# A change to a kernel

A Trainium2 kernel in Tile. Each change is traced through the code before it is run; then its result is given, and at the end why.

## The inputs

From the reference program:

~~~python
D_MODEL = 1024
BATCH = 1
SEQ = 256
DEPTH = 2
N_MIXERS = 2
N_CONV_LAYERS = (DEPTH + 1) // 2
N_ATTN_LAYERS = DEPTH // 2
D_FF = 2816
CONV_WIDTH = 31
N_HEADS = 16
HEAD_DIM = D_MODEL // N_HEADS
D_ATTN = N_HEADS * HEAD_DIM
BLOCK_Q = 128
RMS_EPS = 1e-6
LN_EPS = 1e-5
kernel_name = "macaron_conv_stickbreaking_hybrid"
_first_inputs = setup_inputs
_narrow_inputs = setup_inputs
_drawn_inputs = setup_inputs
def setup_inputs(seed: int = 0) -> dict:
    key = jax.random.key(seed)
    ks = jax.random.split(key, 16)
    f32 = jnp.float32
    nrm = lambda k, shape, scale: jax.random.normal(k, shape, f32) * scale
    return {
        "x": jax.random.normal(ks[0], (BATCH, SEQ, D_MODEL), f32),
        "norm_g": 1.0 + nrm(ks[1], (DEPTH, 3, D_MODEL), 0.01),
        "final_g": 1.0 + nrm(ks[2], (D_MODEL,), 0.01),
        "ffn_w_in": nrm(ks[3], (DEPTH, 2, D_MODEL, 2 * D_FF), D_MODEL ** -0.5),
        "ffn_w_out": nrm(ks[4], (DEPTH, 2, D_FF, D_MODEL), D_FF ** -0.5),
        "conv_w_pw1": nrm(ks[5], (N_CONV_LAYERS, D_MODEL, 2 * D_MODEL), D_MODEL ** -0.5),
        "conv_b_pw1": nrm(ks[6], (N_CONV_LAYERS, 2 * D_MODEL), 0.01),
        "conv_w_dw": nrm(ks[7], (N_CONV_LAYERS, CONV_WIDTH, D_MODEL), CONV_WIDTH ** -0.5),
        "conv_b_dw": nrm(ks[8], (N_CONV_LAYERS, D_MODEL), 0.01),
        "conv_ln_g": 1.0 + nrm(ks[9], (N_CONV_LAYERS, D_MODEL), 0.01),
        "conv_ln_b": nrm(ks[10], (N_CONV_LAYERS, D_MODEL), 0.01),
        "conv_w_pw2": nrm(ks[11], (N_CONV_LAYERS, D_MODEL, D_MODEL), D_MODEL ** -0.5),
        "conv_b_pw2": nrm(ks[12], (N_CONV_LAYERS, D_MODEL), 0.01),
        "attn_w_qkv": nrm(ks[13], (N_ATTN_LAYERS, D_MODEL, 3 * D_ATTN), D_MODEL ** -0.5),
        "attn_w_o": nrm(ks[14], (N_ATTN_LAYERS, D_ATTN, D_MODEL), D_ATTN ** -0.5),
    }
def setup_inputs(seed=0):
    import zlib
    import numpy as np
    out = dict(_first_inputs(seed))
    spreads = {}
    factors = {'norm_g': 4.982,
     'final_g': 31.096,
     'conv_b_pw1': 8.0,
     'conv_b_dw': 14.248,
     'conv_ln_g': 38.644,
     'conv_ln_b': 40.73,
     'conv_b_pw2': 28.108}
    for name, (base, spread) in spreads.items():
        noise = np.random.default_rng([zlib.crc32(name.encode()), seed]).standard_normal(out[name].shape)
        drawn = base * np.exp(spread * noise) if base else spread * noise
        out[name] = __import__('jax').numpy.asarray(drawn.astype(out[name].dtype))
    for name, factor in factors.items():
        out[name] = (out[name] * factor).astype(out[name].dtype)
    return out
def setup_inputs(seed=0):
    out = dict(_narrow_inputs(seed))
    wider = {'final_g': 6.31, 'conv_ln_g': 5.26, 'conv_ln_b': 5.12, 'conv_b_pw2': 5.22}
    for name, times in wider.items():
        mean = out[name].mean()
        out[name] = (mean + times * (out[name] - mean)).astype(out[name].dtype)
    return out
def setup_inputs(seed=0):
    import zlib
    import numpy as np
    out = dict(_drawn_inputs(seed))
    spreads = {}
    factors = {}
    for name, (base, spread) in spreads.items():
        noise = np.random.default_rng([zlib.crc32(name.encode()), seed]).standard_normal(out[name].shape)
        drawn = base * np.exp(spread * noise) if base else spread * noise
        out[name] = __import__('jax').numpy.asarray(drawn.astype(out[name].dtype))
    for name, factor in factors.items():
        out[name] = (out[name] * factor).astype(out[name].dtype)
    return out
~~~

## The kernel

This version passes the check below.

~~~python
from contextlib import ExitStack
import concourse.bass as bass
import concourse.tile as tile
from concourse import mybir
from concourse.masks import make_identity
from concourse._compat import with_exitstack
F32 = mybir.dt.float32
F32R = mybir.dt.float32r
BF16 = mybir.dt.bfloat16
AF = mybir.ActivationFunctionType
ALU = mybir.AluOpType
P = 128
D = 1024
KD = D // P
T = 2
DFF = 2816
NJ = DFF // 256
TAPS = 31
HEADS = 16
NPAIR = HEADS // 2
RMS_EPS = 1e-6
LN_EPS = 1e-5
NEG = -1.0e30
PAD = 224
@with_exitstack
def trunk_kernel(
    ctx: ExitStack,
    tc: tile.TileContext,
    x, norm_g, final_g, ffn_w_in, ffn_w_out,
    conv_w_pw1, conv_b_pw1, conv_w_dw, conv_b_dw, conv_ln_g, conv_ln_b,
    conv_w_pw2, conv_b_pw2, attn_w_qkv, attn_w_o,
    out,
):
    nc = tc.nc
    first_pool = ctx.enter_context(tc.tile_pool(name="first_pool", bufs=1))
    ring = ctx.enter_context(tc.tile_pool(name="ring", bufs=6))
    operands = ctx.enter_context(tc.tile_pool(name="operands", bufs=1))
    rawp = ctx.enter_context(tc.tile_pool(name="rawp", bufs=3))
    acts = ctx.enter_context(tc.tile_pool(name="acts", bufs=1))
    const = ctx.enter_context(tc.tile_pool(name="const", bufs=1))
    wk = ctx.enter_context(tc.tile_pool(name="wk", bufs=2))
    ps_u = ctx.enter_context(tc.tile_pool(name="ps_u", bufs=2, space=bass.MemoryType.PSUM))
    ps_t = ctx.enter_context(tc.tile_pool(name="ps_t", bufs=2, space=bass.MemoryType.PSUM))
    ps_v = ctx.enter_context(tc.tile_pool(name="ps_v", bufs=1, space=bass.MemoryType.PSUM))
    xt = [acts.tile([P, D], F32, name=f"x{t}") for t in range(T)]
    xv = x[0].rearrange("(t p) d -> t p d", p=P)
    ov = out[0].rearrange("(t p) d -> t p d", p=P)
    nc.gpsimd.memset(first_pool.tile([P, PAD], F32, name="pad"), 0.0)
    xT = operands.tile([P, T, KD, 2, P], F32R, name="xT")
    NG, NV = 48, 16 + 8
    grow = const.tile([NG, P], F32, name="grow")
    nc.scalar.dma_start(grow, norm_g.rearrange("i j (k p) -> (i j k) p", p=P))
    for n in range(2):
        nc.sync.dma_start(xt[0][:, n * 512 : n * 512 + 512], xv[0][:, n * 512 : n * 512 + 512])
    ident = const.tile([P, P], F32, name="ident")
    make_identity(nc, ident)
    vrow = const.tile([NV, P], F32, name="vrow")
    gvec = const.tile([P, NG], F32, name="gvec")
    vec = const.tile([P, NV], F32, name="vec")
    def load_rows_T(dst, src, n):
        ps = ps_t.tile([P, 512], F32, tag="tr", name="pst_vec")
        nc.tensor.transpose(ps[:, :n], src, ident[:n, :n])
        nc.vector.tensor_copy(dst, ps[:, :n])
    load_rows_T(gvec, grow, NG)
    def load_vecs():
        r0 = 0
        for src in (
            conv_b_pw1.rearrange("i (k p) -> (i k) p", p=P),
            conv_b_dw.rearrange("i (k p) -> (i k) p", p=P),
        ):
            n = src.shape[0]
            load(vrow[r0 : r0 + n, :], src)
            r0 += n
        load_rows_T(vec, vrow, NV)
    B1, BD = 0, 16
    wq = const.tile([P, 32, 8], F32, name="wq")
    ind = const.tile([P, 32], F32, name="ind")
    nc.vector.tensor_reduce(ind, ident.rearrange("p (c i) -> p c i", i=4), axis=mybir.AxisListType.X, op=ALU.add)
    def load(dst, src):
        tc.keep_in_program_order(nc.sync.dma_start(dst, src))
    def load_conv_consts():
        load_vecs()
        for dst, src in ((fg, conv_ln_g), (lnb, conv_ln_b)):
            load(dst, src[0:1, :].broadcast_to([P, D]))
        for b in range(2):
            rows = wk.tile([P, 4, 32], F32, tag="sg", name="rows")
            nc.gpsimd.memset(rows, 0.0)
            cols = slice(512 * b, 512 * b + 512)
            for m in range(8):
                i = 0 if m else 1
                load(
                    rows[16 * m : 16 * m + 16, i:, :],
                    conv_w_dw[0, 4 * m + i - 1 : 4 * m + 3, cols].rearrange("i (g c) -> g i c", c=32),
                )
            rowc = wk.tile([P, 32, 4], F32, tag="rowc", name="rowc")
            nc.gpsimd.tensor_copy(rowc, rows.rearrange("p i c -> p c i"))
            ps = ps_t.tile([P, 512], F32, tag="tr", name="pst_wq")
            nc.tensor.transpose(ps[:, :P], rowc.rearrange("p c i -> p (c i)"), ident)
            nc.vector.tensor_copy(
                wq[:, 16 * b : 16 * b + 16, :], ps[:, :P].rearrange("p (m g) -> p g m", g=16)
            )
    half = const.tile([P, 1], F32, name="half")
    nc.gpsimd.memset(half, -0.5)
    warm = const.tile([P, 1], F32, name="warm")
    nc.scalar.activation(warm, half, AF.Sigmoid)
    fg = const.tile([P, D], F32, name="fg")
    lnb = const.tile([P, D], F32, name="lnb")
    maskn = const.tile([P, P], BF16, name="maskn")
    identb = const.tile([P, P], BF16, name="identb")
    uid = [0]
    def nm(s):
        uid[0] += 1
        return f"{s}_{uid[0]}"
    def split(hi, lo, src, eng=None, copy=nc.scalar.copy):
        copy(hi, src)
        (eng or nc.vector).tensor_tensor(lo, src, hi.bitcast(F32), op=ALU.subtract)
    lo_mix = [nc.vector, nc.gpsimd]
    def load_w(src, shape, eng=None, pieces=2, by_k=None):
        raw = rawp.tile([P, *shape], F32, tag="raw", name=nm("raw"))
        hi = ring.tile([P, *shape], F32R, tag="hi", name=nm("hi"))
        lo = ring.tile([P, *shape], F32R, tag="lo", name=nm("lo"))
        if by_k is not None:
            for a in range(shape[0]):
                nc.sync.dma_start(raw[:, a], by_k[:, a])
        else:
            for c, s in enumerate(src):
                nc.sync.dma_start(raw[:, :, c, :], s)
        step = shape[0] // pieces
        for a in range(0, shape[0], step):
            ks = slice(a, a + step)
            split(hi[:, ks], lo[:, ks], raw[:, ks], eng[(a // step) % len(eng)] if eng else None)
        return hi, lo
    def load_pairs(w, c0, c1, n, **kw):
        wv = w.rearrange("(k p) n -> p k n", p=P)
        return [
            load_w([wv[:, 4 * h : 4 * h + 4, c : c + n] for c in (c0, c1)], [4, 2, n], **kw) for h in range(2)
        ]
    def load_rows(w, k0, **kw):
        wv = w.rearrange("(k p) n -> p k n", p=P)
        hi, lo = load_w([wv[:, k0 : k0 + 2, :]], [2, 1, D], **kw)
        return hi[:, :, 0, :], lo[:, :, 0, :]
    def mm3(ps, lh, ll, rh, rl, start, stop):
        nc.tensor.matmul(ps, lh, rh, start=start, stop=False)
        nc.tensor.matmul(ps, lh, rl, start=False, stop=False)
        nc.tensor.matmul(ps, ll, rh, start=False, stop=stop)
    def rstd_of(ssum, scale, eps, name):
        v = wk.tile([P, 1], F32, tag="v1", bufs=4, name=nm("var"))
        nc.gpsimd.tensor_scalar(v, ssum, scale, eps, op0=ALU.mult, op1=ALU.add)
        r = wk.tile([P, 1], F32, tag=name, bufs=2, name=nm(name))
        nc.gpsimd.tensor_tensor(r, v, half, op=ALU.pow)
        return r
    def rms_stats(t):
        sq = wk.tile([P, D], F32, tag="sc4", name=nm("sq"))
        ss = wk.tile([P, 1], F32, tag="ss", bufs=4, name=nm("ss"))
        nc.scalar.activation(sq, xt[t], AF.Square, accum_out=ss)
        return rstd_of(ss, 1.0 / D, RMS_EPS, f"rstd{t}")
    def boundary(t, gi, copy=nc.scalar.copy):
        h, l = xT[:, t, :, 0, :], xT[:, t, :, 1, :]
        for q in range(2):
            ps = ps_t.tile([P, 4, P], F32, tag="tr", name=nm("ptr"))
            for i in range(4):
                k = 4 * q + i
                nc.tensor.transpose(ps[:, i, :], xt[t][:, k * P : (k + 1) * P], ident)
            xg = wk.tile([P, 4, P], F32, tag="B", bufs=4, name=nm("xg"))
            g = gvec[:, gi * 8 + 4 * q : gi * 8 + 4 * q + 4]
            nc.vector.tensor_tensor(xg, ps, g.unsqueeze(2).broadcast_to([P, 4, P]), op=ALU.mult)
            split(h[:, 4 * q : 4 * q + 4, :], l[:, 4 * q : 4 * q + 4, :], xg, copy=copy)
        return h, l, rms_stats(t)
    def u_mm(t, hT, units, n):
        ps = ps_u.tile([P, 512], F32, tag="u", name=nm("psu"))
        h, l, _ = hT
        for k in range(KD):
            wh, wl = units[k // 4]
            mm3(ps[:, :n], h[:, k, :], l[:, k, :], wh[:, k % 4], wl[:, k % 4], k == 0, k == KD - 1)
        return ps
    def u_cm(units):
        wts = [(h[:, k, :], l[:, k, :]) for h, l in units for k in range(h.shape[1])]
        ps = ps_u.tile([P, T, 2, P], F32, tag="u", name=nm("psc"))
        for k, (h, l) in enumerate(wts):
            last = k == KD - 1
            if not last:
                nc.tensor.matmul(ps, h, xT[:, :, k, :, :], start=k == 0, stop=False)
            nc.tensor.matmul(ps[:, :, 0, :], l, xT[:, :, k, 0, :], start=False, stop=False)
            if last:
                nc.tensor.matmul(ps, h, xT[:, :, k, :, :], start=False, stop=True)
        u = wk.tile([P, T, P], F32, tag="A", bufs=13, name=nm("u"))
        nc.scalar.copy(u, ps[:, :, 1, :])
        nc.vector.tensor_tensor(u, ps[:, :, 0, :], u, op=ALU.add)
        return u
    def row_rstd(hTs):
        pr = ps_t.tile([P, T, P], F32, tag="tr", name=nm("pr"))
        for t in range(T):
            rb = wk.tile([P, P], F32, tag="A", bufs=13, name=nm("rb"))
            nc.gpsimd.tensor_copy(rb, hTs[t][2].broadcast_to([P, P]))
            nc.tensor.transpose(pr[:, t, :], rb, ident)
        rrow = acts.tile([P, T, P], F32, tag="rrow", name=nm("rrow"))
        nc.vector.tensor_copy(rrow, pr)
        return rrow
    def ffn(i, f, gi, hTs, next_gi, first=None, hook=None, final=False):
        w_in, w_out = ffn_w_in[i, f], ffn_w_out[i, f]
        pv = [
            [ps_v.tile([P, 512], F32, tag=f"v{t}{n}", name=nm("psv")) for n in range(2)]
            for t in range(T)
        ]
        act, aT = {}, {}
        def U(t, j, units):
            rstd = hTs[t][2]
            ps = u_mm(t, hTs[t], units, 512)
            s = wk.tile([P, 256], F32, tag="A", bufs=13, name=nm("s"))
            nc.scalar.activation(s, ps[:, 0:256], AF.Sigmoid, scale=rstd)
            p = wk.tile([P, 256], F32, tag="A", bufs=13, name=nm("p"))
            nc.vector.scalar_tensor_tensor(p, ps[:, 0:256], rstd, s, op0=ALU.mult, op1=ALU.mult)
            a = wk.tile([P, 256], F32, tag="A", bufs=13, name=nm("a"))
            nc.vector.scalar_tensor_tensor(a, ps[:, 256:512], rstd, p, op0=ALU.mult, op1=ALU.mult)
            act[t, j] = a
        def A(t, j):
            a = act.pop((t, j))
            pt = ps_t.tile([P, 2, P], F32, tag="tr", name=nm("ptr"))
            for q in range(2):
                nc.tensor.transpose(pt[:, q, :], a[:, q * P : (q + 1) * P], ident)
            ah = operands.tile([P, 2, P], F32R, tag="H", bufs=4, name=nm("ah"))
            al = operands.tile([P, 2, P], F32R, tag="L", bufs=4, name=nm("al"))
            split(ah, al, pt)
            aT[t, j] = [ah[:, q, :] for q in range(2)], [al[:, q, :] for q in range(2)]
        def C(j, units, rrow):
            hs, ls = [], []
            for q in range(2):
                for c in range(2):
                    u = u_cm([w[:, :, c, q * P : (q + 1) * P] for w in unit] for unit in units)
                    if c == 0:
                        nc.vector.tensor_tensor(u, u, rrow, op=ALU.mult)
                        a = wk.tile([P, T, P], F32, tag="A", bufs=13, name=nm("s"))
                        nc.scalar.activation(a, u, AF.Sigmoid)
                        nc.vector.tensor_tensor(a, a, u, op=ALU.mult)
                        nc.gpsimd.tensor_tensor(a, a, rrow, op=ALU.mult)
                    else:
                        nc.vector.tensor_tensor(a, a, u, op=ALU.mult)
                ah = operands.tile([P, T, P], F32R, tag="H", bufs=4, name=nm("ah"))
                al = operands.tile([P, T, P], F32R, tag="L", bufs=4, name=nm("al"))
                split(ah, al, a)
                hs.append(ah)
                ls.append(al)
            for t in range(T):
                aT[t, j] = [h[:, t, :] for h in hs], [l[:, t, :] for l in ls]
        def V(t, j, unit, qs=(0, 1)):
            ah, al = aT[t, j]
            wh, wl = unit
            order = [(0, 0), (0, 1), (1, 0), (1, 1)]
            if j == NJ - 1:
                order = [(0, 0), (1, 0), (0, 1), (1, 1)]
            for q, n in order:
                if q not in qs:
                    continue
                ns = slice(n * 512, (n + 1) * 512)
                mm3(
                    pv[t][n], ah[q], al[q], wh[:, q, ns], wl[:, q, ns],
                    j == 0 and q == 0, j == NJ - 1 and q == 1,
                )
        def end(t):
            for n in range(2):
                ns = slice(n * 512, (n + 1) * 512)
                nc.vector.scalar_tensor_tensor(
                    xt[t][:, ns], pv[t][n], 0.5, xt[t][:, ns], op0=ALU.mult, op1=ALU.add
                )
            if final:
                sq = wk.tile([P, D], F32, tag="sc4", name=nm("sq"))
                ss = [wk.tile([P, 1], F32, tag="ss", bufs=4, name=nm("ss")) for _ in range(2)]
                for n in range(2):
                    ns = slice(n * 512, (n + 1) * 512)
                    nc.scalar.activation(sq[:, ns], xt[t][:, ns], AF.Square, accum_out=ss[n])
                    nc.vector.tensor_tensor(xt[t][:, ns], xt[t][:, ns], fg[:, ns], op=ALU.mult)
                s0 = wk.tile([P, 1], F32, tag="v1", bufs=4, name=nm("s0"))
                nc.gpsimd.tensor_scalar(s0, ss[0], 1.0 / D, RMS_EPS, op0=ALU.mult, op1=ALU.add)
                v = wk.tile([P, 1], F32, tag="v1", bufs=4, name=nm("var"))
                nc.gpsimd.tensor_scalar(v, ss[1], 1.0 / D, s0, op0=ALU.mult, op1=ALU.add)
                rstd = wk.tile([P, 1], F32, tag="rstd0", name=nm("rstd"))
                nc.gpsimd.tensor_tensor(rstd, v, half, op=ALU.pow)
                o = wk.tile([P, D], F32, tag="sc4", name=nm("o"))
                nc.vector.tensor_scalar(o[:, :512], xt[t][:, :512], rstd, None, op0=ALU.mult)
                nc.sync.dma_start(ov[t][:, :512], o[:, :512])
                nc.scalar.activation(o[:, 512:], xt[t][:, 512:], AF.Copy, scale=rstd)
                nc.scalar.dma_start(ov[t][:, 512:], o[:, 512:])
                return None
            return boundary(t, next_gi)
        outs = [None, None]
        prev = None
        for j in range(NJ):
            if j == 0 and first:
                units = first
            else:
                units = load_pairs(w_in, 256 * j, DFF + 256 * j, 256, pieces=2 if j else 4)
            vu = load_rows(w_out, 2 * j)
            if j == 1:
                rrow = row_rstd(hTs)
            if j == 0:
                for t in range(T):
                    U(t, j, units)
                for t in range(T):
                    A(t, j)
            else:
                C(j, units, rrow)
            if j == NJ - 1:
                V(0, j - 1, prev)
                V(1, j - 1, prev, (0,))
                V(0, j, vu)
                outs[0] = end(0)
                V(1, j - 1, prev, (1,))
                V(1, j, vu)
                outs[1] = end(1)
            elif j:
                for t in range(T):
                    V(t, j - 1, prev)
            prev = vu
            if j == 5 and hook:
                hook()
        return outs
    def conv(hTs, next_gi):
        H = TAPS
        SW = H - 3 + T * P
        acc = [
            operands.tile([P, T * P], F32, tag="HL"[k // 4], bufs=4, name=nm("acc")) for k in range(KD)
        ]
        up, sks, wbs, vunits = [], {}, [], []
        b2 = wk.tile([P, D], F32, tag="sc4", name="b2")
        nc.sync.dma_start(b2, conv_b_pw2[0:1, :].broadcast_to([P, D]))
        def U(t, ks, units):
            n = len(ks)
            ps = u_mm(t, hTs[t], units, 2 * n * P)
            vg = wk.tile([P, 2 * n, P], F32, tag="B", bufs=4, name=nm("vg"))
            nc.scalar.activation(vg, ps[:, : 2 * n * P], AF.Copy, scale=hTs[t][2])
            pt = ps_t.tile([P, 4, P], F32, tag="tr", name=nm("ptr"))
            for q in range(2 * n):
                nc.tensor.transpose(pt[:, q, :], vg[:, q, :], ident)
            for q, k in enumerate(ks):
                s = wk.tile([P, P], F32, tag="sg", name=nm("sg"))
                nc.scalar.activation(s, pt[:, n + q, :], AF.Sigmoid, bias=vec[:, B1 + 8 + k : B1 + 9 + k])
                nc.vector.scalar_tensor_tensor(
                    up[k][:, H + t * P : H + (t + 1) * P],
                    pt[:, q, :], vec[:, B1 + k : B1 + k + 1], s, op0=ALU.add, op1=ALU.mult,
                )
        def weights(e):
            wb = ring.tile([P, 2, 32, 32], F32, tag=("hi", "lo")[e % 2], name=nm("wb"))
            for i in range(2):
                k = 2 * e + i
                nc.gpsimd.tensor_tensor(
                    wb[:, i],
                    ind.unsqueeze(1).broadcast_to([P, 32, 32]),
                    wq[:, 4 * k : 4 * k + 4, :].rearrange("p g m -> p (g m)").unsqueeze(2)
                    .broadcast_to([P, 32, 32]),
                    op=ALU.mult,
                )
            wbs.append(wb)
        def shifted(k, a, b):
            if k not in sks:
                sks[k] = wk.tile([P, 4, SW], F32, tag="sk", bufs=4, name=nm("sk"))
            for g in range(4):
                v = up[k][32 * g : 32 * g + 32, a:b]
                nc.scalar.dma_start(
                    sks[k][:, g, a:b], bass.AP(tensor=v.tensor, offset=v.offset, ap=[v.ap[0], [1, 4], [1, b - a]])
                )
        def taps(k, tb, nt):
            wb, sk = wbs[k // 2][:, k % 2], sks[k]
            pc = ps_v.tile([P, nt * P], F32, tag=f"v{k % 2}1", name=nm("pc"))
            for m in range(8):
                for g in range(4):
                    c = 4 * m + tb * P
                    nc.tensor.matmul(
                        pc[32 * g : 32 * g + 32, :], wb[:, 8 * g + m, :], sk[:, g, c : c + nt * P],
                        start=m == 0, stop=m == 7,
                    )
            nc.scalar.activation(
                acc[k][:, tb * P : (tb + nt) * P], pc, AF.Identity, bias=vec[:, BD + k : BD + k + 1]
            )
        stats, pls = {}, {}
        def norm_in(t, q):
            if t not in stats:
                stats[t] = wk.tile([P, 2, 6], F32, tag="st", name=nm("st"))
            pl = ps_v.tile([P, 4, P], F32, tag=f"v{t}{q}", name=nm("pl"))
            for i in range(4):
                nc.tensor.transpose(pl[:, i, :], acc[4 * q + i][:, t * P : (t + 1) * P], ident)
            nc.vector.bn_stats(stats[t][:, q, :], pl.rearrange("p k c -> p (k c)"))
            pls[t, q] = pl
        def norm_out(t):
            st = stats[t]
            mv = wk.tile([P, 2], F32, tag="mv", name=nm("mv"))
            nc.vector.bn_aggr(mv, st.rearrange("p a b -> p (a b)"))
            rstd = rstd_of(mv[:, 1:2], 1.0, LN_EPS, "lnr")
            fh, fl = xT[:, t, :, 0, :], xT[:, t, :, 1, :]
            for q in range(2):
                qs = slice(512 * q, 512 * q + 512)
                pl = pls[t, q].rearrange("p k c -> p (k c)")
                z = wk.tile([P, 512], F32, tag="B", bufs=4, name=nm("z"))
                m = wk.tile([P, 512], F32, tag="B", bufs=4, name=nm("m"))
                nc.vector.scalar_tensor_tensor(
                    z, pl, mv[:, 0:1], fg[:, qs], op0=ALU.subtract, op1=ALU.mult
                )
                nc.vector.scalar_tensor_tensor(z, z, rstd, lnb[:, qs], op0=ALU.mult, op1=ALU.add)
                nc.scalar.activation(m, z, AF.Sigmoid)
                nc.vector.tensor_tensor(m, z, m, op=ALU.mult)
                pt = ps_t.tile([P, 4, P], F32, tag="tr", name=nm("ptr"))
                for i in range(4):
                    nc.tensor.transpose(pt[:, i, :], m[:, i * P : (i + 1) * P], ident)
                split(fh[:, 4 * q : 4 * q + 4, :], fl[:, 4 * q : 4 * q + 4, :], pt)
            return fh, fl
        mid = {}
        for e in range(4):
            ks = (2 * e, 2 * e + 1)
            units = load_pairs(conv_w_pw1[0], ks[0] * P, D + ks[0] * P, 2 * P, pieces=4)
            weights(e)
            for _ in ks:
                up.append(wk.tile([P, H + T * P], F32, tag="A", bufs=13, name=nm("up")))
                nc.gpsimd.memset(up[-1][:, :H], 0.0)
            for t in range(T):
                U(t, ks, units)
                if e >= 2:
                    for k in ks:
                        shifted(k, *((0, SW - P), (SW - P, SW))[t])
            if e < 2:
                for k in ks:
                    shifted(k, 0, SW)
            if e == 0:
                for t in range(T):
                    nc.gpsimd.tensor_tensor(xt[t], xt[t], b2, op=ALU.add)
            if e in (1, 2):
                for k in (2 * e - 2, 2 * e - 1):
                    taps(k, 0, T)
            if e == 2:
                for t in range(T):
                    norm_in(t, 0)
            vunits.append(load_rows(conv_w_pw2[0], 2 * e))
        for t in range(T):
            for k in range(4, 8):
                taps(k, t, 1)
            norm_in(t, 1)
            mid[t] = norm_out(t)
        outs = []
        for t in range(T):
            fh, fl = mid[t]
            for n in range(2):
                ns = slice(n * 512, (n + 1) * 512)
                pv = ps_v.tile([P, 512], F32, tag=f"v{t}{n}", name=nm("psv"))
                for k in range(KD):
                    wh, wl = vunits[k // 2]
                    mm3(pv, fh[:, k, :], fl[:, k, :], wh[:, k % 2, ns], wl[:, k % 2, ns], k == 0, k == KD - 1)
                nc.vector.tensor_tensor(xt[t][:, ns], pv, xt[t][:, ns], op=ALU.add)
            outs.append(boundary(t, next_gi))
        return outs
    def attention(hTs, next_gi):
        scale = 1.0 / 8.0
        wv = attn_w_qkv[0].rearrange("(k p) (c n) -> p k c n", p=P, c=3)
        nc.gpsimd.memset(maskn, 0.0)
        nc.gpsimd.affine_select(
            out=maskn, in_=maskn, compare_op=ALU.is_gt, fill=NEG, base=0, pattern=[[-1, P]], channel_multiplier=1
        )
        make_identity(nc, identb)
        W0, W1 = P + 1, 2 * P + 1
        WS = W0 + W1
        ones = wk.tile([P, WS], F32, tag="sk", bufs=4, name="ones")
        nc.gpsimd.memset(ones, 0.0)
        nc.gpsimd.memset(ones[:, P : P + 1], 1.0)
        nc.gpsimd.memset(ones[:, WS - 1 : WS], 1.0)
        nbs = []
        for i in range(2):
            nb = wk.tile([P, WS], F32, tag="sk", bufs=4, name=f"nb{i}")
            nc.gpsimd.memset(nb, 0.0)
            nbs.append(nb)
        vs, qks, atts, aTs, oTs, vus, outs = {}, {}, {}, {}, {}, {}, []
        def load_v(g, pieces=2):
            return [
                load_w([wv[:, 4 * h : 4 * h + 4, 2, g * 512 : g * 512 + 512]], [4, 1, 512], pieces=pieces)
                for h in range(2)
            ]
        def project_v(g, t, units):
            ps = u_mm(t, hTs[t], units, 512)
            if t == 0:
                vs[g] = wk.tile([P, T, 512], F32, tag="sc4", name=nm("vs"))
            nc.scalar.activation(vs[g][:, t, :], ps, AF.Copy, scale=hTs[t][2])
        def load_qk(p):
            return load_w([wv[:, :, c, p * P : (p + 1) * P] for c in range(2)], [KD, 2, P])
        def project_qk(p, c, unit):
            u = u_cm([[w[:, :, c, :] for w in unit]])
            if c == 0:
                qks[p] = wk.tile([P, 2, T, P], F32, tag="B", bufs=4, name=nm("qk"))
            nc.gpsimd.tensor_tensor(qks[p][:, c], u, rrow, op=ALU.mult)
        def scores(p):
            qk = qks.pop(p)
            halves = [slice(64 * e, 64 * e + 64) for e in range(2)]
            pzs = [ps_v.tile([P, 3, P], F32, tag=f"v1{e}", name=nm("pz")) for e in range(2)]
            for q, ks in ((0, slice(0, 1)), (1, slice(0, 2))):
                for pz, es in zip(pzs, halves):
                    nc.tensor.matmul(
                        pz[:, q : 2 * q + 1, :], qk[es, 0, q, :], qk[es, 1, ks, :], start=True, stop=False
                    )
                for pz in pzs:
                    nc.tensor.matmul(pz[:, 2 * q, :], identb, maskn, start=False, stop=True)
            for e in range(2):
                pz, nb = pzs[e], nbs[e]
                be = wk.tile([P, 3, P], F32, tag="B", bufs=4, name=nm("be"))
                nc.scalar.activation(nb[:, 0:P], pz[:, 0, :], AF.Sigmoid, scale=-scale)
                nc.scalar.activation(
                    nb[:, W0 : W0 + 2 * P], pz[:, 1:3, :].rearrange("p a b -> p (a b)"), AF.Sigmoid, scale=-scale
                )
                nc.scalar.activation(be, pz, AF.Sigmoid, scale=scale)
                sc = wk.tile([P, WS], F32, tag="A", bufs=13, name=nm("scan"))
                nc.vector.tensor_tensor_scan(
                    sc[:, ::-1], nb[:, ::-1], ones[:, ::-1], 1.0, op0=ALU.mult, op1=ALU.add
                )
                a = wk.tile([P, 3, P], F32, tag="A", bufs=13, name=nm("aa"))
                nc.vector.tensor_tensor(a[:, 0, :], be[:, 0, :], sc[:, 1 : P + 1], op=ALU.mult)
                nc.vector.tensor_tensor(
                    a[:, 1:3, :].rearrange("p a b -> p (a b)"), be[:, 1:3, :].rearrange("p a b -> p (a b)"),
                    sc[:, W0 + 1 :], op=ALU.mult,
                )
                atts[p, e] = a
        def transpose_a(p):
            for e in range(2):
                a = atts.pop((p, e))
                pa = ps_t.tile([P, 3, P], F32, tag="tr", name=nm("pa"))
                for c in range(3):
                    nc.tensor.transpose(pa[:, c, :], a[:, c, :], ident)
                aT = wk.tile([P, 3, P], F32, tag="A", bufs=13, name=nm("aT"))
                nc.vector.tensor_copy(aT, pa)
                aTs[p, e] = aT
        def weigh(p):
            po = ps_v.tile([P, T, P], F32, tag="v00", name=nm("po"))
            v0, v1 = (vs[p // 4][:, t, p % 4 * P : (p % 4 + 1) * P] for t in range(T))
            at = [aTs.pop((p, e)) for e in range(2)]
            halves = [slice(64 * e, 64 * e + 64) for e in range(2)]
            for aT, es in zip(at, halves):
                nc.tensor.matmul(po[es, :, :], v0[:, es], aT[:, 0:2, :], start=True, stop=False)
            for aT, es in zip(at, halves):
                nc.tensor.matmul(po[es, 1, :], v1[:, es], aT[:, 2, :], start=False, stop=True)
            oh = operands.tile([P, T, P], F32R, tag="H", bufs=4, name=nm("oh"))
            ol = operands.tile([P, T, P], F32R, tag="L", bufs=4, name=nm("ol"))
            split(oh, ol, po)
            oTs[p] = (oh, ol)
        def wo(g, t, ns=(0, 1)):
            if g not in vus:
                vus[g] = load_rows(attn_w_o[0], 2 * g)
            wh, wl = vus[g]
            for n in ns:
                cs = slice(n * 512, (n + 1) * 512)
                ps = ps_u.tile([P, 512], F32, tag="u", name=nm("pwo"))
                for q in range(2):
                    oh, ol = oTs[2 * g + q]
                    mm3(ps, oh[:, t, :], ol[:, t, :], wh[:, q, cs], wl[:, q, cs], q == 0, q == 1)
                nc.vector.tensor_tensor(xt[t][:, cs], ps, xt[t][:, cs], op=ALU.add)
        vu = load_v(0, 4)
        project_v(0, 0, vu)
        rrow = row_rstd(hTs)
        for i in range(NPAIR):
            unit = load_qk(i)
            project_qk(i, 0, unit)
            if i == 1:
                project_v(0, 1, vu)
            project_qk(i, 1, unit)
            if i >= 2:
                transpose_a(i - 2)
            if i >= 1:
                scores(i - 1)
            if i == 3:
                vu = load_v(1)
            if i in (3, 4):
                project_v(1, i - 3, vu)
            if i >= 2:
                weigh(i - 2)
            if i == 5:
                wo(0, 0)
                wo(0, 1)
        last = NPAIR - 1
        transpose_a(last - 1)
        scores(last)
        wo(1, 0)
        wo(1, 1)
        weigh(last - 1)
        wo(2, 0)
        transpose_a(last)
        wo(2, 1, (0,))
        weigh(last)
        wo(2, 1, (1,))
        for t in range(T):
            wo(3, t)
            outs.append(boundary(t, next_gi))
        return outs
    hTs = [boundary(0, 0, nc.vector.tensor_copy)]
    wv = ffn_w_in[0, 0].rearrange("(k p) (c n) -> p k c n", p=P, c=2)[:, :, :, :256]
    nc.sync.dma_start(xt[1], xv[1])
    first = [
        load_w(None, [4, 2, 256], eng=eng, pieces=4, by_k=wv[:, 4 * h : 4 * h + 4])
        for h, eng in enumerate(([nc.vector, nc.gpsimd, nc.gpsimd, nc.vector], lo_mix[::-1]))
    ]
    hTs.append(boundary(1, 0))
    hTs = ffn(0, 0, 0, hTs, 1, first=first, hook=load_conv_consts)
    hTs = conv(hTs, 2)
    hTs = ffn(0, 1, 2, hTs, 3)
    hTs = ffn(1, 0, 3, hTs, 4)
    hTs = attention(hTs, 5)
    nc.sync.dma_start(fg, final_g.rearrange("(o d) -> o d", o=1).broadcast_to([P, D]))
    ffn(1, 1, 5, hTs, None, final=True)
_INS = [
    "x", "norm_g", "final_g", "ffn_w_in", "ffn_w_out", "conv_w_pw1", "conv_b_pw1", "conv_w_dw", "conv_b_dw",
    "conv_ln_g", "conv_ln_b", "conv_w_pw2", "conv_b_pw2", "attn_w_qkv", "attn_w_o",
]
def kernel(**inputs):
    import numpy as np
    import concourse.bacc as bacc
    from concourse.bass_utils import run_bass_kernel_spmd
    nc = bacc.Bacc("TRN2", target_bir_lowering=False, num_devices=1, dynamic_dma_scratch_size=1024)
    arrays, args = {}, []
    for name in _INS:
        a = np.ascontiguousarray(inputs[name])
        arrays[f"in_{name}_dram"] = a
        args.append(
            nc.dram_tensor(f"in_{name}_dram", a.shape, mybir.dt.from_np(a.dtype), kind="ExternalInput").ap()
        )
    o = nc.dram_tensor("out_dram", (1, T * P, D), F32, kind="ExternalOutput").ap()
    with tile.TileContext(nc) as tc:
        trunk_kernel(tc, *args, o)
    r = run_bass_kernel_spmd(nc, [arrays], core_ids=[0])
    return r.results[0]["out_dram"]
~~~

## The check

Each version is built for the chip and then run in the instruction-level simulator with its race detector on. The run must end, and the outputs must be finite and agree with the reference within bounds. A version can fail by a data race, a semaphore race, a deadlock, NaN or inf, wrong values, a read of memory that it has not written, or a refusal by the build. The simulator fills memory that was never written with NaN and refuses most reads of bytes that still belong to an earlier tile. Tile gives a tile its slot at its first write; tiles of one tag take their slots in the order in which the code first writes them, while other ready work may be reordered; a deadlock over slots is found when the kernel is built.

## Change 1, to the kernel above

~~~diff
--- before.py
+++ after.py
@@ -166,12 +166,14 @@
             nc.vector.tensor_tensor(xg, ps, g.unsqueeze(2).broadcast_to([P, 4, P]), op=ALU.mult)
             split(h[:, 4 * q : 4 * q + 4, :], l[:, 4 * q : 4 * q + 4, :], xg, copy=copy)
         return h, l, rms_stats(t)
-    def u_mm(t, hT, units, n):
+    def u_mm(t, hT, units, n, between=None):
         ps = ps_u.tile([P, 512], F32, tag="u", name=nm("psu"))
         h, l, _ = hT
         for k in range(KD):
             wh, wl = units[k // 4]
             mm3(ps[:, :n], h[:, k, :], l[:, k, :], wh[:, k % 4], wl[:, k % 4], k == 0, k == KD - 1)
+            if between is not None and k == 2:
+                between()
         return ps
     def u_cm(units):
         wts = [(h[:, k, :], l[:, k, :]) for h, l in units for k in range(h.shape[1])]
@@ -321,28 +323,40 @@
             operands.tile([P, T * P], F32, tag="HL"[k // 4], bufs=4, name=nm("acc")) for k in range(KD)
         ]
         up, sks, wbs, vunits = [], {}, [], []
-        b2 = wk.tile([P, D], F32, tag="sc4", name="b2")
-        nc.sync.dma_start(b2, conv_b_pw2[0:1, :].broadcast_to([P, D]))
-        def U(t, ks, units):
-            n = len(ks)
-            ps = u_mm(t, hTs[t], units, 2 * n * P)
-            vg = wk.tile([P, 2 * n, P], F32, tag="B", bufs=4, name=nm("vg"))
-            nc.scalar.activation(vg, ps[:, : 2 * n * P], AF.Copy, scale=hTs[t][2])
-            pt = ps_t.tile([P, 4, P], F32, tag="tr", name=nm("ptr"))
-            for q in range(2 * n):
-                nc.tensor.transpose(pt[:, q, :], vg[:, q, :], ident)
-            for q, k in enumerate(ks):
-                s = wk.tile([P, P], F32, tag="sg", name=nm("sg"))
-                nc.scalar.activation(s, pt[:, n + q, :], AF.Sigmoid, bias=vec[:, B1 + 8 + k : B1 + 9 + k])
-                nc.vector.scalar_tensor_tensor(
-                    up[k][:, H + t * P : H + (t + 1) * P],
-                    pt[:, q, :], vec[:, B1 + k : B1 + k + 1], s, op0=ALU.add, op1=ALU.mult,
-                )
+        units = {}
+        def load_chunk(e):
+            units[e] = load_pairs(conv_w_pw1[0], 2 * e * P, D + 2 * e * P, 2 * P, pieces=4)
+        def load_out(c):
+            vunits.append(load_rows(conv_w_pw2[0], 2 * c))
+        pending = []
+        def finish():
+            if pending:
+                pending.pop()()
+        def U(e, t):
+            ps = u_mm(t, hTs[t], units[e], 512, between=finish)
+            vg = wk.tile([P, 4, P], F32, tag="B", bufs=4, name=nm("vg"))
+            nc.scalar.activation(vg, ps, AF.Copy, scale=hTs[t][2])
+            def gate():
+                pt = ps_t.tile([P, 4, P], F32, tag="tr", name=nm("ptr"))
+                for q in range(4):
+                    nc.tensor.transpose(pt[:, q, :], vg[:, q, :], ident)
+                for q, k in enumerate((2 * e, 2 * e + 1)):
+                    s = wk.tile([P, P], F32, tag="sg", name=nm("sg"))
+                    nc.scalar.activation(s, pt[:, 2 + q, :], AF.Sigmoid, bias=vec[:, B1 + 8 + k : B1 + 9 + k])
+                    nc.vector.scalar_tensor_tensor(
+                        up[k][:, H + t * P : H + (t + 1) * P],
+                        pt[:, q, :], vec[:, B1 + k : B1 + k + 1], s, op0=ALU.add, op1=ALU.mult,
+                    )
+                    if e == 3:
+                        shifted(k, *((0, SW - P), (SW - P, SW))[t])
+                    elif t == T - 1:
+                        shifted(k, 0, SW)
+            pending.append(gate)
         def weights(e):
             wb = ring.tile([P, 2, 32, 32], F32, tag=("hi", "lo")[e % 2], name=nm("wb"))
             for i in range(2):
                 k = 2 * e + i
-                nc.gpsimd.tensor_tensor(
+                nc.vector.tensor_tensor(
                     wb[:, i],
                     ind.unsqueeze(1).broadcast_to([P, 32, 32]),
                     wq[:, 4 * k : 4 * k + 4, :].rearrange("p g m -> p (g m)").unsqueeze(2)
@@ -355,12 +369,12 @@
                 sks[k] = wk.tile([P, 4, SW], F32, tag="sk", bufs=4, name=nm("sk"))
             for g in range(4):
                 v = up[k][32 * g : 32 * g + 32, a:b]
-                nc.scalar.dma_start(
+                (nc.scalar if k % 2 else nc.sync).dma_start(
                     sks[k][:, g, a:b], bass.AP(tensor=v.tensor, offset=v.offset, ap=[v.ap[0], [1, 4], [1, b - a]])
                 )
-        def taps(k, tb, nt):
+        def taps(k, tb, nt, pool, tag):
             wb, sk = wbs[k // 2][:, k % 2], sks[k]
-            pc = ps_v.tile([P, nt * P], F32, tag=f"v{k % 2}1", name=nm("pc"))
+            pc = pool.tile([P, nt * P], F32, tag=tag, name=nm("pc"))
             for m in range(8):
                 for g in range(4):
                     c = 4 * m + tb * P
@@ -368,10 +382,12 @@
                         pc[32 * g : 32 * g + 32, :], wb[:, 8 * g + m, :], sk[:, g, c : c + nt * P],
                         start=m == 0, stop=m == 7,
                     )
+                if m == 3:
+                    finish()
             nc.scalar.activation(
                 acc[k][:, tb * P : (tb + nt) * P], pc, AF.Identity, bias=vec[:, BD + k : BD + k + 1]
             )
-        stats, pls = {}, {}
+        stats, pls, ms = {}, {}, {}
         def norm_in(t, q):
             if t not in stats:
                 stats[t] = wk.tile([P, 2, 6], F32, tag="st", name=nm("st"))
@@ -380,12 +396,12 @@
                 nc.tensor.transpose(pl[:, i, :], acc[4 * q + i][:, t * P : (t + 1) * P], ident)
             nc.vector.bn_stats(stats[t][:, q, :], pl.rearrange("p k c -> p (k c)"))
             pls[t, q] = pl
-        def norm_out(t):
+        def norm(t):
             st = stats[t]
             mv = wk.tile([P, 2], F32, tag="mv", name=nm("mv"))
             nc.vector.bn_aggr(mv, st.rearrange("p a b -> p (a b)"))
             rstd = rstd_of(mv[:, 1:2], 1.0, LN_EPS, "lnr")
-            fh, fl = xT[:, t, :, 0, :], xT[:, t, :, 1, :]
+            ms[t] = []
             for q in range(2):
                 qs = slice(512 * q, 512 * q + 512)
                 pl = pls[t, q].rearrange("p k c -> p (k c)")
@@ -397,53 +413,79 @@
                 nc.vector.scalar_tensor_tensor(z, z, rstd, lnb[:, qs], op0=ALU.mult, op1=ALU.add)
                 nc.scalar.activation(m, z, AF.Sigmoid)
                 nc.vector.tensor_tensor(m, z, m, op=ALU.mult)
-                pt = ps_t.tile([P, 4, P], F32, tag="tr", name=nm("ptr"))
-                for i in range(4):
-                    nc.tensor.transpose(pt[:, i, :], m[:, i * P : (i + 1) * P], ident)
-                split(fh[:, 4 * q : 4 * q + 4, :], fl[:, 4 * q : 4 * q + 4, :], pt)
-            return fh, fl
-        mid = {}
-        for e in range(4):
-            ks = (2 * e, 2 * e + 1)
-            units = load_pairs(conv_w_pw1[0], ks[0] * P, D + ks[0] * P, 2 * P, pieces=4)
-            weights(e)
-            for _ in ks:
-                up.append(wk.tile([P, H + T * P], F32, tag="A", bufs=13, name=nm("up")))
-                nc.gpsimd.memset(up[-1][:, :H], 0.0)
+                ms[t].append(m)
+        def turn(t, q):
+            pt = ps_t.tile([P, 4, P], F32, tag="tr", name=nm("ptr"))
+            for i in range(4):
+                nc.tensor.transpose(pt[:, i, :], ms[t][q][:, i * P : (i + 1) * P], ident)
+            ks = slice(4 * q, 4 * q + 4)
+            split(xT[:, t, ks, 0, :], xT[:, t, ks, 1, :], pt)
+        def out_mm(t, n):
+            ns = slice(n * 512, (n + 1) * 512)
+            pv = ps_v.tile([P, 512], F32, tag=f"v{t}{n}", name=nm("psv"))
+            for k in range(KD):
+                wh, wl = vunits[k // 2]
+                mm3(
+                    pv, xT[:, t, k, 0, :], xT[:, t, k, 1, :], wh[:, k % 2, ns], wl[:, k % 2, ns],
+                    k == 0, k == KD - 1,
+                )
+            nc.vector.tensor_tensor(xt[t][:, ns], pv, xt[t][:, ns], op=ALU.add)
+        for _ in range(KD):
+            up.append(wk.tile([P, H + T * P], F32, tag="A", bufs=13, name=nm("up")))
+            nc.gpsimd.memset(up[-1][:, :H], 0.0)
+        outs = []
+        with tc.manual_schedule(engines={mybir.EngineType.PE, mybir.EngineType.SP}):
+            load_chunk(0)
+            load_chunk(1)
+            U(0, 0)
+            weights(0)
+            U(0, 1)
+            load_chunk(2)
+            U(1, 0)
+            weights(1)
+            load_chunk(3)
+            U(1, 1)
+            b2 = wk.tile([P, D], F32, tag="sc4", name="b2")
+            nc.sync.dma_start(b2, conv_b_pw2[0:1, :].broadcast_to([P, D]))
+            taps(0, 0, T, ps_v, "v01")
+            U(2, 0)
+            load_out(0)
+            taps(1, 0, T, ps_v, "v11")
+            weights(2)
+            U(2, 1)
             for t in range(T):
-                U(t, ks, units)
-                if e >= 2:
-                    for k in ks:
-                        shifted(k, *((0, SW - P), (SW - P, SW))[t])
-            if e < 2:
-                for k in ks:
-                    shifted(k, 0, SW)
-            if e == 0:
-                for t in range(T):
-                    nc.gpsimd.tensor_tensor(xt[t], xt[t], b2, op=ALU.add)
-            if e in (1, 2):
-                for k in (2 * e - 2, 2 * e - 1):
-                    taps(k, 0, T)
-            if e == 2:
-                for t in range(T):
-                    norm_in(t, 0)
-            vunits.append(load_rows(conv_w_pw2[0], 2 * e))
-        for t in range(T):
-            for k in range(4, 8):
-                taps(k, t, 1)
-            norm_in(t, 1)
-            mid[t] = norm_out(t)
-        outs = []
-        for t in range(T):
-            fh, fl = mid[t]
-            for n in range(2):
-                ns = slice(n * 512, (n + 1) * 512)
-                pv = ps_v.tile([P, 512], F32, tag=f"v{t}{n}", name=nm("psv"))
-                for k in range(KD):
-                    wh, wl = vunits[k // 2]
-                    mm3(pv, fh[:, k, :], fl[:, k, :], wh[:, k % 2, ns], wl[:, k % 2, ns], k == 0, k == KD - 1)
-                nc.vector.tensor_tensor(xt[t][:, ns], pv, xt[t][:, ns], op=ALU.add)
-            outs.append(boundary(t, next_gi))
+                nc.vector.tensor_tensor(xt[t], xt[t], b2, op=ALU.add)
+            taps(2, 0, T, ps_v, "v01")
+            U(3, 0)
+            weights(3)
+            for c in range(1, 4):
+                load_out(c)
+            taps(3, 0, T, ps_v, "v11")
+            U(3, 1)
+            taps(4, 0, 1, ps_v, "v01")
+            norm_in(0, 0)
+            taps(5, 0, 1, ps_v, "v11")
+            taps(6, 0, 1, ps_u, "u")
+            taps(7, 0, 1, ps_u, "u")
+            taps(4, 1, 1, ps_u, "u")
+            norm_in(0, 1)
+            norm(0)
+            taps(5, 1, 1, ps_u, "u")
+            norm_in(1, 0)
+            taps(6, 1, 1, ps_u, "u")
+            turn(0, 0)
+            taps(7, 1, 1, ps_u, "u")
+            turn(0, 1)
+            norm_in(1, 1)
+            norm(1)
+            out_mm(0, 0)
+            out_mm(0, 1)
+            for q in range(2):
+                turn(1, q)
+            out_mm(1, 0)
+            outs.append(boundary(0, next_gi))
+            out_mm(1, 1)
+        outs.append(boundary(1, next_gi))
         return outs
     def attention(hTs, next_gi):
         scale = 1.0 / 8.0
~~~

### Trace

1. The hunks in order.
 - `u_mm` gains `between`, called after k == 2 of its eight k trips.
 - Conv `U` becomes `U(e, t)`. The transposes (`ps_t` "tr"), sigmoids ("sg"), `up` writes and `shifted` DMAs move into a deferred `gate` held in `pending`.
 - `weights` moves from `nc.gpsimd` to `nc.vector`.
 - `shifted` uses SP for even k and ACT for odd k.
 - `taps` takes a pool and tag ("v01", "v11" of `ps_v`, or "u" of `ps_u`) and calls `finish()` after m == 3.
 - `norm_out` splits into `norm` and `turn`; `ms` keeps the m tiles (tag "B", 4 slots).
 - `out_mm` is factored out. All eight `up` tiles are made first (tag "A", 13 slots).
 - The body runs under `tc.manual_schedule` for PE and SP. The `b2` load moves, and its add goes to `nc.vector`.

2. `between` in `u_mm`. Other callers pass nothing, so nothing changes for them. In conv, transposes into a "tr" bank fall inside an open accumulation in a "u" bank. Could `first_mm` clear the open group? The Trainium skill's PSUM page limits the clearing to one 2 KiB bank and the written quadrants. "u" and "tr" are different pool slots, hence different banks. The same holds for `finish()` within `taps`, where pc lies in "v01", "v11" or "u".

3. Does every gate run exactly once? U(0,0) finds nothing and leaves g00. U(0,1) runs g00, U(1,0) runs g01, U(1,1) runs g10. taps(0) runs g11. U(2,0) finds nothing; taps(1) runs g20. U(2,1) finds nothing; taps(2) runs g21. U(3,0) finds nothing; taps(3) runs g30. U(3,1) finds nothing; taps(4,0) runs g31. Eight gates, never two in `pending`, so `pop()` loses none. Each closure keeps its own `e`, `t`, `vg`.

4. Are `up` and `sk` written before use? `shifted(0)` and `shifted(1)` come in g01, before taps(0); k = 2, 3 in g11, inside taps(0), before taps(2). k = 4, 5 come in g21, inside taps(2), before taps(4). For k = 6, 7, g30 does (0, 156) and g31 does (156, 284). With four shifts the first reads `up` columns 0..158; g30 has written through 31 + 128 - 1 = 158. The second reads up to 286, the last column of 287. taps(7, 0, 1) reads to 28 + 128 = 156 and taps(7, 1, 1) to 284. Both limits match exactly.

5. Slots of "sk" (4). sk[4] takes the slot of sk[0], whose last reader taps(0) is earlier; sk[5] follows taps(1); sk[6] follows taps(2). sk[7] is first written by g30, inside taps(3), while sk[3] is still read for m = 4..7. Is that a cycle? The DMA for odd k is on ACT, which is not in the manual set. The remaining matmuls of taps(3) need sk[3], `wbs[1]` and their own bank, all already obtained. PE proceeds, the slot frees, and the DMA then runs; no PE instruction before taps(7, 0) needs sk[7]. No cycle.

6. Ring "hi" (6 slots), first writes in order: chunk0 h0 h1, chunk1 h2 h3, wb0 h4, chunk2 h5 h6, chunk3 h7 h8, out0 h9, wb2 h10, out1..3 h11 h12 h13. h6 and h7 wait for U(0,1); h8 and h9 for U(1,1); h10 for taps(1), which ends wb0; h11 and h12 for U(2,1); h13 for U(3,1). h8 is written in code before U(1,1), but U(1,1) uses only chunk1 and the write is on ACT. The same goes for h13 and U(3,1), which reads chunk3.

7. Ring "lo": l0..l3, chunk2 l4 l5, wb1 l6, chunk3 l7 l8, out0 l9, wb3 l10, out1..3 l11 l12 l13. l6 and l7 wait for U(0,1), l8 and l9 for U(1,1), l10 and l11 for U(2,1), l12 for taps(3), which ends wb1, and l13 for U(3,1). None of those PE blocks reads the waiting tile.

8. SP in program order with three "raw" slots: could a load stand ahead of a `shifted` that PE needs and itself wait for that PE work? SP order is chunk0, chunk1 (r0..r3), chunk2 (r4 r5), shifted(0), chunk3 (r6 r7), b2, shifted(2), out0 (r8), shifted(4), out1..3 (r9 r10 r11), shifted(6) twice. r5 waits for the split of r2; r7 for that of r4 (h5, l4, which fit the first six). r8 waits for r5 (h6, after U(0,1)). r9 waits for r6; r10 for r7 (h8, l8, after U(1,1)); r11 for r8 (h9, l9, after U(1,1)). All those PE blocks precede taps(6, 0), the first reader of sk[6]. shifted(0) needs g01, in U(1,0), which needs only chunk1. The two orders agree.

9. `b2` uses "sc4" (2 slots), behind the two `sq` tiles of the preceding ffn. The vector add precedes every `out_mm` add into `xt`, so the sum is kept.

10. PSUM tags. "v01" goes taps(0), taps(2), taps(4,0), `pl` of norm_in(0,1), out_mm(0,1). "v11" goes taps(1), taps(3), taps(5,0), `pl` of norm_in(1,1), out_mm(1,1). "v00" and "v10" hold one `pl`, then one out_mm each. Every predecessor's last reader (an ACT Identity, or `norm`) stands earlier. The six "u" taps rotate over two banks, each freed by its ACT read. Banks stay 2 + 2 + 4 = 8.

11. Are `acc` pieces complete for `norm_in`? norm_in(0,0) uses acc[0..3], from taps(0..3). norm_in(0,1) uses acc[4..7] at t = 0, after taps(4..7, 0). norm_in(1,0) uses acc[0..3]. norm_in(1,1) comes after taps(7, 1). Complete.

12. Tag "B" (4 slots). norm(0) fills z, m, z, m; the m tiles live until turn(0, q). norm(1) comes after both turns in code. A vg is ended by its gate, and the last gate runs in taps(4,0), before norm(0). boundary(0) takes `xg` after turn(1, q). PE does not have to pass a waiting B tile.

13. `xT` reuse. turn(0, q) writes the t = 0 half after U(3,0) has read it; turn(1, q) follows U(3,1). boundary(0) rewrites t = 0 after out_mm(0, 0) and out_mm(0, 1), while out_mm(1, 1) reads only t = 1. Tile tracks these hazards and sets the waits. `xt[0]` has both adds before boundary(0).

14. Operand legality. `weights` on VectorE takes two SBUF fp32 inputs starting at partition 0 and writes SBUF. The Trainium skill's VectorE page puts the hang with inputs that start in different quadrants, which is absent here. The `ps` passed whole to `activation` is the same 512 columns as before; `2 + q` equals the former `n + q` with n = 2.

15. Arithmetic order per output is unchanged; `vunits` has four entries, read as k // 2. The eight `up` tiles fit 13 "A" slots, and no other "A" tile is first written within conv. The body of `manual_schedule` is not printed; it is read as keeping PE and SP in written order.

16. Weighing. No fault was found. The riskiest new access is the first write of sk[7] inside taps(3); it closes because `(nc.scalar if k % 2 else nc.sync)` puts it on ACT and taps(3) can finish without it. Next is the SP order of step 8, which also closes. The forecast is a pass, with residual risk in the scheduler's treatment of the manual order.

Verdict before the run: it passes the check (chance of passing: 80 in 100).

### Result

The version passed the check. It also gave the right result on a Trainium2 chip.

## Why change 1 passed

A near version deadlocked:

~~~text
DeadlockException: Deadlock detected!
Tile sk_394_2499 (needed by I-2500, InstDMACopy from kernel.py::372) is waiting for a slot of tag 'sk' of pool 'wk' (bufs=4); all of that tag's slots are held by sk_358_2223, sk_360_2231, sk_376_2390, sk_378_2398.
Tile lo_462_3166 (needed by I-3170, InstTensorTensor from kernel.py::116) is waiting for a slot of tag 'lo' of pool 'ring' (bufs=6); all of that tag's slots are held by lo_365_2282, lo_384_2452, lo_387_2460, lo_390_2468, wb_343_2129, wb_381_2447.
[cut]
~~~

From that version to this one:

~~~diff
--- before.py
+++ after.py
@@ -456,10 +456,10 @@
             for t in range(T):
                 nc.vector.tensor_tensor(xt[t], xt[t], b2, op=ALU.add)
-            taps(2, 0, 1, ps_v, "v01")
+            taps(2, 0, T, ps_v, "v01")
             U(3, 0)
             weights(3)
             for c in range(1, 4):
                 load_out(c)
-            taps(3, 0, 1, ps_v, "v11")
+            taps(3, 0, T, ps_v, "v11")
             U(3, 1)
             taps(4, 0, 1, ps_v, "v01")
@@ -468,9 +468,8 @@
             taps(6, 0, 1, ps_u, "u")
             taps(7, 0, 1, ps_u, "u")
-            taps(2, 1, 1, ps_u, "u")
+            taps(4, 1, 1, ps_u, "u")
             norm_in(0, 1)
             norm(0)
-            for k in (3, 4, 5):
-                taps(k, 1, 1, ps_u, "u")
+            taps(5, 1, 1, ps_u, "u")
             norm_in(1, 0)
             taps(6, 1, 1, ps_u, "u")
~~~

The weak point is the four-slot "sk" tag. sk[6] needs the slot of sk[2], and sk[7] that of sk[3]. PE runs in written order under `tc.manual_schedule`, so both old tiles must be fully read before `taps(6, 0, 1, ps_u, "u")` and `taps(7, 0, 1, ps_u, "u")`. `taps(2, 0, T, ps_v, "v01")` and `taps(3, 0, T, ps_v, "v11")` read both time halves there, and `taps(3, ...)` can finish without sk[7].

The near version read only the first half. `taps(2, 1, 1, ps_u, "u")` stood after the taps of 6 and 7, and the second half of 3 came later still. The message shows `sk_394_2499` waiting on four held tiles. These are likely sk[2] to sk[5], with sk_394 as sk[6]. The shift DMA waits for sk[2], whose last reader stands on PE behind a reader of sk[6]: a cycle. `wb_343_2129`, likely wbs[1] kept by the second half of taps 3, fits the same cause; the `lo_462_3166` wait is likely a consequence.

The deciding rule comes from the code (four slots, PE order) and the message (no free slot). The near version yielded no program; this one also ran correctly on the chip.

The trace in hindsight. Step 5 decided it: "sk[6] follows taps(2)", and sk[7] follows the end of taps(3), which needs nothing from sk[7]. It holds because both calls pass `T`, a point the step does not spell out. Recounting the gates, the sk columns (158 and 286), the ring and raw waits and the six "u" taps finds no false number. Step 16 credits the odd-k ACT queue for sk[7]; that placement is not needed, since by code order taps(3) waits for no later SP instruction (a variant with it on SP is not run). Step 15 rested on the unprinted body of `manual_schedule`; the pass fits its reading. The pass settles the slot doubts of steps 5 to 8 and 12.

To carry over. When a change fixes the PE order and splits a pass over a tile into early and late parts, check that the tile's last reader stands before the first reader of the tile that takes its slot.
